# A change to a kernel

A Trainium2 kernel in raw Bass for eight cores. Each change is traced through the code before it is run; then its result is given, and at the end why.

## The inputs

From the reference program:

~~~python
D_MODEL = 1024
BATCH = 1
SEQ = 1024
DEPTH = 1
CHUNK = 64
N_META = 16
N_HEADS = 8
HEAD_DIM = 64
V_HEAD_DIM = 2 * HEAD_DIM
QK_COLS = N_HEADS * 2 * HEAD_DIM
ATTN_WIDTH = N_HEADS * V_HEAD_DIM
ROPE_DIMS = HEAD_DIM // 4
ROPE_THETA = 500000.0
Q_BLOCK = 128
NEG_INF = -1e30
CONV_WIDTH = D_MODEL
CONV_K = 31
SPLIT_IDX = [QK_COLS, 2 * QK_COLS, 2 * QK_COLS + ATTN_WIDTH,
             2 * QK_COLS + ATTN_WIDTH + 2 * CONV_WIDTH]
IN_COLS = 2 * QK_COLS + ATTN_WIDTH + 2 * CONV_WIDTH + 2 * D_MODEL
PEER_HEADS = 8
PEER_KEYS = 128
PEER_N = PEER_KEYS * PEER_KEYS
PEER_DKEY = 256
PEER_TOPK = 16
PEER_TOKEN_BLOCK = 128
LN_EPS = 1e-5
DEEPNORM_ALPHA = (2 * DEPTH) ** 0.25
DEEPNORM_BETA = (8 * DEPTH) ** -0.25
kernel_name = "hybrid_diffattn_conformer_peer_block"
~~~

The reference program's inputs, by name, type and shape, before any split over the cores:

~~~text
x: float32 [1, 1024, 1024]
meta: float32 [16, 1024]
ln_in_g: float32 [1024]
ln_in_b: float32 [1024]
w_in: float32 [1, 1024, 7168]
b_in: float32 [1, 7168]
lambda_q1: float32 [1, 64]
lambda_k1: float32 [1, 64]
lambda_q2: float32 [1, 64]
lambda_k2: float32 [1, 64]
subln_g: float32 [1, 128]
w_attn_proj: float32 [1, 1024, 1024]
dw_kernel: float32 [1, 31, 1024]
dw_bias: float32 [1, 1024]
conv_ln_g: float32 [1, 1024]
conv_ln_b: float32 [1, 1024]
w_conv_proj: float32 [1, 1024, 1024]
b_conv_proj: float32 [1, 1024]
w_out: float32 [1, 1024, 1024]
b_out: float32 [1, 1024]
ln1_g: float32 [1, 1024]
ln1_b: float32 [1, 1024]
peer_wq: float32 [1, 1024, 2048]
peer_subkeys: float32 [1, 8, 2, 128, 128]
peer_u: float32 [1, 16384, 1024]
peer_v: float32 [1, 16384, 1024]
ln2_g: float32 [1, 1024]
ln2_b: float32 [1, 1024]
~~~

## The kernel

This version passes the check below. Parts that the changes do not touch are left out, as marked.

~~~python
import math
import concourse.bass as bass
from concourse import mybir
F32 = mybir.dt.float32
F32R = mybir.dt.float32r
U32 = mybir.dt.uint32
ACT = mybir.ActivationFunctionType
ALU = mybir.AluOpType
AX = mybir.AxisListType
CORES = 8
P = 128
D = 1024
KD = D // P
T = 1024
M = 16
L = T + M
CHUNK = 64
HEADS = 8
HD = 64
ROT = HD // 8
TAPS = 31
PAD = TAPS - 1
K = 16
# ... lines 24 to 29 stand in the diff
LAM_INIT = 0.8 - 0.6 * math.exp(0.0)
LOWEST = -3.0e38
O_LIMIT = 1.6e18
MASKED = -1e30
OWN = PAD
META = PAD + T
COLS = PAD + L
C_QKV = 0
C_GLU = C_QKV + 12
C_QKV2 = C_GLU + 16
C_FILL = C_QKV2 + 12
FILL_GROUPS = [("gate", 0), ("gate", 1), ("conv", 0), ("gate", 2), ("conv", 1), ("gate", 3)]
C_ATTN = C_FILL + 4 * len(FILL_GROUPS)
C_OUT = C_ATTN + 8
C_QUERY = C_OUT + 8
C_U = C_QUERY + 16
C_V = C_U + 128
CHUNKS = C_V + 128
# ... lines 48 to 51 left out
BATCHES = P // BATCH
GATES = [36 + 5 * b // 2 for b in range(BATCHES)]
# ... lines 54 to 64 stand in the diff
        self.raw, self.hi, self.lo, self.landed, self.made = [], [], [], [], []
        self.raw_before, self.parts_before = [], []
# ... lines 67 to 82 left out
        self.eng, self.sem, self.n = eng, sem, 0
    def mark(self, ins):
        ins.then_inc(self.sem, 1)
        self.n += 1
        return self.n
    def then(self, ins):
        self.eng.wait_ge(self.sem, self.mark(ins))
def row(ap, n=P):
    return ap.rearrange("(o d) -> o d", o=1).to_broadcast([n, ap.shape[0]])
def tile_cols(t):
    if t == TILES - 1:
        return META, M
    return OWN + t * P, P
def encoder_block(nc, A, out):
    def sem(name):
        return nc.alloc_semaphore(name=name)
    base = 16512
    def place(name, shape, at, dt=F32):
        return nc.alloc_sbuf_tensor_at(name, shape, dt, offset=base + at)
    KB = 1024
    identity = place("identity", [P, P], 0)
    X = 512 + 64 * KB
    TAIL = X + 128 * KB
    HT = COLS * KD * 4
    KT = X + 2 * HT
    VA = KT + HALF * L * 4
    hT = place("hT", [P, 2, KD, COLS], X, F32R)
    hT_hi, hT_lo = hT[:, 0, :, :], hT[:, 1, :, :]
    kT = place("kT", [P, HALF, L], KT)
    v_sb = place("v_sb", [P, TILES, BANK], VA)
    W = VA + TILES * BANK * 4
    h_own = place("h_own", [P, D], W)
    UP = W + 4 * KB
    u_pad = place("u_pad", [P, KD, PAD + P], UP)
    YC = UP + KD * (PAD + P) * 4
    y_conv = place("y_conv", [P, KD, P], YC)
    MK = YC + 4 * KB
    kmask = place("kmask", [P, L], MK, F32R)
    PR = MK + L * 4
    prob = place("prob", [P, 2, L], PR)
    slot_at = [512 + 4 * KB * j for j in range(16)] + [TAIL + 4 * KB, TAIL + 8 * KB, VA, VA + 4 * KB, VA + 14 * KB, PR + 4 * KB]
    raw_slot = [place(f"raw{j}", [P, D], x) for j, x in enumerate(slot_at)]
    part_slot = [place(f"part{j}", [P, D], x, F32R) for j, x in enumerate(slot_at)]
    ring = Ring()
    WT = PR + 2 * L * 4
    wT = place("wT", [P, TILES, P], WT)
    QT = WT + TILES * P * 4
# ... lines 130 to 147 stand in the diff
    cd = [beside(f"cd{f}", KD + 4 + f) for f in range(2)]
    v_bias = [beside(f"v_bias{f}", KD + 6 + f) for f in range(2)]
# ... lines 150 to 153 left out
    y_tok = place("y_tok", [P, D], UP)
# ... lines 155 to 195 left out
    at = SM
    def small(name, shape, dt=F32):
        nonlocal at
        n = 4
        for x in shape[1:]:
            n *= x
        h = place(name, shape, at, dt)
        at += (n + 31) // 32 * 32
        return h
    cos_t = small("cos_t", [P, TILES, ROT])
    sin_t = small("sin_t", [P, TILES, ROT])
    taps = small("taps", [P, KD, TAPS])
    hmask = small("hmask", [P, PAD])
# ... lines 209 to 215 stand in the diff
    lam = small("lam", [P, 6])
    sub_g = small("sub_g", [P, 2])
    stats = small("stats", [P, 2, 6])
    mv = small("mv", [P, 2, 2])
    std = small("std", [P, 2, 2])
    negmax = small("negmax", [P, 2])
    sums = small("sums", [P, 2, 2])
    rr = small("rr", [P, 2, 2])
    o_ms = small("o_ms", [P, 5, HEADS])
# ... lines 225 to 230 stand in the diff
    first_in, rope_in, mask_in, param_in = sem("first_in"), sem("rope_in"), sem("mask_in"), sem("param_in")
    qkb_in, vb_in = sem("qkb_in"), sem("vb_in")
    x_first = [sem("x_first0"), sem("x_first1")]
    x_in = [sem("x_in0"), sem("x_in1")]
    x_used, ln_var, ln_std, ln_xn = sem("x_used"), sem("ln_var"), sem("ln_std"), sem("ln_xn")
    ln_tr, ln_hi, ln_lo = sem("ln_tr"), sem("ln_hi"), sem("ln_lo")
    chain, act_chain, eps_set = sem("chain"), sem("act_chain"), sem("eps_set")
# ... lines 238 to 244 stand in the diff
    y_tr, y_ev, y_var, y_std, y_hat = (sem("y_" + x) for x in ("tr", "ev", "var", "std", "hat"))
    z_tr, z_s, z_hi, z_lo = (sem("z_" + x) for x in ("tr", "s", "hi", "lo"))
    tgb_in, cdb_in, ga_ev, ga_th = (sem(x) for x in ("tgb_in", "cdb_in", "ga_ev", "ga_th"))
    o_small, o_var, o_std, o_norm = (sem("o_" + x) for x in ("small", "var", "std", "norm"))
# ... lines 249 to 257 left out
    ge, g_mm, g_ev = (sem(x) for x in ("ge", "g_mm", "g_ev"))
    hot_dve, hot_act, hot_bare = (sem(x) for x in ("hot_dve", "hot_act", "hot_bare"))
    vt, cf_done, ch, cl = sem("vt"), sem("cf_done"), sem("ch"), sem("cl")
    ln2_in, f_first, f_var, f_std = (sem(x) for x in ("ln2_in", "f_first", "f_var", "f_std"))
# ... lines 262 to 268 stand in the diff
            return A["weights"][C_OUT + OUT_ORDER[i - C_OUT]]
        if i < C_U:
            return A["weights"][i]
        return A["u"][i - C_U] if i < C_V else A["v"][i - C_V]
    def hi(i):
        return part_slot[ring.hi[i]][:, :]
    def lo(i):
# ... lines 276 to 279 left out
    S = [five[:, 0:L], five[:, 5 * BANK - L:5 * BANK]]
    REST = L - 2 * BANK
    KEY_RUNS = [[(0, BANK), (BANK, BANK), (2 * BANK, REST)], [(REST, BANK), (REST + BANK, BANK), (0, REST)]]
    W_AT = [(5, j * P) for j in range(4)] + [(6, P + j * P) for j in range(3)] + [(5, 0), (5, P)]
# ... lines 284 to 288 left out
    def half_tiles(bank, f, n=P):
        return PS[:, bank, :].rearrange("p (k c) -> p k c", k=4)[:, :, 0:n]
# ... lines 291 to 295 left out
    def meta_part(j, c0):
        return j == TILES - 1 and c0 == META
    def ln_bank(f):
        return 6 + f
    def scaled_by_act(b):
        return b % 3 != 2
    def batch_count(b):
# ... lines 303 to 310 stand in the diff
        first = qkv_first(half)
        if u == 0:
# ... lines 313 to 326 stand in the diff
            sp.dma_start(xin[:, 0, :], A["x"][0]).then_inc(x_first[0], 16)
# ... lines 328 to 335 stand in the diff
                    sp.wait_ge(used, ring.raw_before[i] + 1)
                sp.dma_start(raw(i), chunk_source(i)).then_inc(raw_in[ring.raw[i]], 16)
                if i == 1:
                    sp.dma_start(xin[:, 1, :], A["x"][1]).then_inc(x_first[1], 16)
# ... lines 340 to 348 left out
        def _(pool):
            for dst, src in ((cos_t[:, :, :], A["rope_cos"]), (sin_t[:, :, :], A["rope_sin"])):
                pool.dma_start(dst, src).then_inc(rope_in, 16)
            for j in range(2, TILES):
                pool.wait_ge(x_used, j - 1)
                if j < TILES - 1:
                    pool.dma_start(xin[:, j % 2, :], A["x"][j]).then_inc(x_in[j % 2], 16)
# ... lines 356 to 362 stand in the diff
                             (lamv[:, 0, :], row(A["lambda_q1"])), (lamv[:, 1, :], row(A["lambda_k1"])),
# ... lines 364 to 371 stand in the diff
                    pool.dma_start(half_row[:, :], row(A[name][g * BANK:g * BANK + BANK])).then_inc(count, 16)
            bias_rows(tg, "gate_bias", range(4), tgb_in)
# ... lines 374 to 379 left out
        def _(pe):
# ... lines 381 to 407 left out
            def turn(src, banks, count):
                for f in range(2):
                    for k in range(4):
                        ins = nc.tensor.transpose(PS[:, banks[f], k * P:k * P + P],
                                                  src[:, (4 * f + k) * P:(4 * f + k + 1) * P], identity[:, :])
                    ins.then_inc(count, 1)
# ... lines 414 to 459 left out
                return ins
            def qkv_unit(half, u):
# ... lines 462 to 475 stand in the diff
                    for e in range(2):
                        k = 2 * q + e
# ... lines 478 to 481 left out
                        ins = three(PS[0:n, bank, :], hT_hi[:, k, c0:c0 + n], hT_lo[:, k, c0:c0 + n],
                                    hi(c)[:, w], lo(c)[:, w], k == 0, k == KD - 1)
                    if one:
# ... lines 485 to 499 stand in the diff
                    r = slice(m * HD, m * HD + HD)
                    c, n = KEY_RUNS[m][i]
                    if at == 0:
                        nc.tensor.matmul(S[m][:, c:c + n], qT[r, h, :], kT[r, h, c:c + n], start=True, stop=False)
                        return
# ... lines 505 to 510 stand in the diff
                run(0, 2, 1, at_rest)
                for i in range(2):
# ... lines 513 to 546 left out
            for half in range(2):
                if half == 0:
                    pe.wait_ge(ln_lo, 2)
# ... lines 550 to 576 stand in the diff
                ahead = AHEAD[half]
# ... lines 578 to 718 left out
        def _(act):
            made = 0
            def high(upto):
                nonlocal made
                for i in range(made, min(upto, CHUNKS)):
                    if i in WHOLE:
                        continue
                    act.wait_ge(raw_in[ring.raw[i]], ring.landed[i])
                    if ring.parts_before[i] is not None:
                        act.wait_ge(used, ring.parts_before[i] + 1)
                    nc.scalar.activation(hi(i), raw(i), ACT.Copy).then_inc(hi_made, 1)
                made = max(made, min(upto, CHUNKS))
            c = Chain(act, act_chain)
            def ln_moments(j):
# ... lines 733 to 740 left out
                nc.scalar.activation(std[0:n, u, 1:2], square, ACT.Sqrt, bias=eps[0:n, :],
                                     scale=1.0 / D).then_inc(ln_std, 1)
            def root(j):
                act.wait_ge(ln_var, j + 1)
                n, u = LN_ROWS[j], j % 2
                nc.scalar.activation(std[0:n, u, 1:2], std[0:n, u, 0:1], ACT.Sqrt).then_inc(ln_std, 1)
            def high_ln(j):
# ... lines 748 to 755 stand in the diff
                    act.wait_ge(turned, f + 1)
                    nc.scalar.activation(dst[:, 4 * f:4 * f + 4, :], half_tiles(banks[f], f), ACT.Copy,
                                         scale=scale).then_inc(count, 1)
            def glu_out(j):
                act.wait_ge(glu_sum, 2 * j + 1)
                nc.scalar.activation(glu_t[:, j % 2, :], glu_t[:, j % 2, :], ACT.Tanh,
                                     scale=0.5).then_inc(glu_ev, 1)
            taken = 0
            def tap_products(upto):
                nonlocal taken
                for x in range(taken, min(upto, 2 * TAPS)):
                    if fused(x):
                        continue
                    k, q = divmod(x, 2)
                    if k >= 2:
                        act.wait_ge(conv_done, 2 * (k - 2) + q + 1)
                    for y in range(4):
                        j = 4 * q + y
                        src = u_pad[:, j, k:k + P]
                        if k == 0:
                            ins = nc.scalar.activation(y_conv[:, j, :], src, ACT.Identity, bias=chan[:, 2, j:j + 1],
                                                       scale=taps[:, j, 0:1])
                        else:
                            ins = nc.scalar.activation(prod[q][:, y, :], src, ACT.Copy, scale=taps[:, j, k:k + 1])
                    ins.then_inc(tap_done, 1)
                taken = max(taken, min(upto, 2 * TAPS))
# ... lines 782 to 784 left out
            high(2)
            root(1)
# ... lines 787 to 800 stand in the diff
                qkv_done(act, half, u)
                nc.scalar.activation(v_sb[0:n, t, :], PS[0:n, unit_bank(u), :],
                                     ACT.Copy).then_inc(v_meta if t == TILES - 1 else v_ev, 1)
# ... lines 804 to 831 left out
            def squares(f):
                act.wait_ge(o_biased, f + 1)
                nc.scalar.activation(o_sq[:, 1, :, :], o_all[:, f * HALF:f * HALF + HALF, :], ACT.Square,
                                     scale=2.0 ** -70).then_inc(o_small, 1)
            for half in range(2):
                first = qkv_first(half)
                fill = C_FILL if half else C_GLU
# ... lines 839 to 845 stand in the diff
                            ln_moments(u + 2)
                    if u == 0:
# ... lines 848 to 877 stand in the diff
                if half:
                    for f in range(2):
                        act.wait_ge(z_tr, f + 1)
                        for k in range(4 * f, 4 * f + 4):
                            ins = nc.scalar.activation(z[:, k, :], PS[:, 5 + f, (k % 4) * P:(k % 4 + 1) * P], ACT.Silu,
                                                       bias=chan[:, 4, k:k + 1], scale=chan[:, 3, k:k + 1])
                        ins.then_inc(z_s, 1)
                for h in range(HALF):
                    g = half * HALF + h
                    if half == 0:
                        glu_out(2 * h)
                    high(fill + 4 * h + AHEAD[half] + 6)
                    act.wait_ge(at_o, g)
                    weights_copy(g, range(2))
                    if h + 1 < HALF:
                        exp_map(half, h + 1, 0)
                    weights_copy(g, [2])
                    if h + 1 < HALF:
# ... lines 896 to 1005 left out
        def _(dve):
            c = Chain(dve, chain)
            made = 0
            def low(upto):
                nonlocal made
                for i in range(made, min(upto, CHUNKS)):
                    if i in WHOLE:
                        continue
                    dve.wait_ge(hi_made, ring.made[i])
                    nc.vector.tensor_tensor(lo(i), raw(i), hi(i).bitcast(F32),
                                            ALU.subtract).then_inc(lo_made, 1)
                made = max(made, min(upto, CHUNKS))
            def moments(x, n, u, count):
                nc.vector.bn_stats(stats[0:n, 0, :], x[0:n, 0:BANK])
                c.then(nc.vector.bn_stats(stats[0:n, 1, :], x[0:n, BANK:D]))
                variance(n, u, count)
# ... lines 1022 to 1024 left out
            def norm(j):
# ... lines 1026 to 1039 left out
                nc.vector.scalar_tensor_tensor(dst, dst, std[0:n, u, 1:2], ln_b[0:n, :], ALU.mult,
                                               ALU.add).then_inc(ln_xn, 1)
            def low_ln(j):
                for f in range(2):
                    dve.wait_ge(ln_hi, 2 * j + f + 1)
# ... lines 1045 to 1054 stand in the diff
                    k = slice(4 * f, 4 * f + 4)
                    dve.wait_ge(high_made, f + 1)
# ... lines 1057 to 1078 left out
            def add_taps(upto):
                nonlocal taken
                for x in range(taken, min(upto, 2 * TAPS)):
                    k, q = divmod(x, 2)
                    if k >= 2:
                        dve.wait_ge(conv_done, 2 * (k - 2) + q + 1)
                    if fused(x):
                        for j in range(4 * q, 4 * q + 4):
                            ins = nc.vector.scalar_tensor_tensor(y_conv[:, j, :], u_pad[:, j, k:k + P],
                                                                 taps[:, j, k:k + 1], y_conv[:, j, :], ALU.mult,
                                                                 ALU.add)
                    else:
                        dve.wait_ge(tap_done, len([z for z in range(x + 1) if not fused(z)]))
                        y = y_conv[:, 4 * q:4 * q + 4, :]
                        ins = nc.vector.tensor_tensor(y, y, prod[q][:, :, :], ALU.add)
                    ins.then_inc(conv_done, 1)
# ... lines 1095 to 1130 stand in the diff
                for m in range(2):
                    nc.vector.tensor_reduce(negmax[:, m:m + 1], S[m], AX.X, ALU.max, negate=True).then_inc(at_mx, 1)
# ... lines 1133 to 1163 left out
            for half in range(2):
                first = qkv_first(half)
                fill = C_FILL if half else C_GLU
                if half == 1:
                    dve.wait_ge(u_done, KD)
                    nc.vector.tensor_tensor(u_pad[:, :, 0:PAD], u_pad[:, :, 0:PAD],
                                            hmask[:, :].unsqueeze(1).to_broadcast([P, KD, PAD]),
                                            ALU.mult).then_inc(u_masked, 1)
                    dve.wait_ge(at_tr, 3 * HALF)
                low(first + 6)
# ... lines 1174 to 1223 stand in the diff
                        maxima(half, h + 1)
                    if half == 0:
# ... lines 1226 to 1467 left out
    for half in range(2):
# ... lines 1469 to 1502 left out
    for core in range(CORES):
        order = [core] + [x for x in range(CORES) if x != core]
        flat = frames.reshape(T, D)
        before = flat[core * P - PAD:core * P] if core else np.concatenate([meta[:PAD - M], meta])
# ... lines 1507 to 1534 left out
~~~

## The check

Each version is built for the chip and then run in the instruction-level simulator with its race detector on. The run must end, and the outputs must be finite and agree with the reference within bounds. A version can fail by a data race, a semaphore race, a deadlock, NaN or inf, wrong values, a read of memory that it has not written, or a refusal by the build. The simulator fills memory that was never written with NaN and refuses most reads of bytes that still belong to an earlier tile.

## Change 1, to the kernel above

~~~diff
--- before.py
+++ after.py
@@ -24,6 +24,8 @@
 KEYS = 128
 HALF = 4
 TILES = T // P + 1
+TURNED = HD + 2 * ROT
+KEY_BLOCKS = [(0, 348), (348, 346), (694, 346)]
 BANK = 512
 LN_EPS = 1e-5
 ALPHA = 2.0 ** 0.25
@@ -54,11 +56,13 @@
 COEFS = 120
 WHOLE = [C_ATTN + x for x in (0, 1, 4, 5)] + [C_OUT + x for x in (4, 5, 6, 7)] + list(range(C_U + SEARCH + 4, C_U + SEARCH + 34))
 BATCHES = P // BATCH
-RUNS = [0, C_ATTN, C_U, C_V]
-SPOTS = [(0, 1, 2, 3, 10, 11, 12, 13, 14, 15), (0, 1, 2, 3, 10, 11, 12, 13, 14, 15, 18, 19, 20, 21),
+RUNS = [0, C_FILL, C_ATTN, C_U, C_V]
+SPOTS = [(0, 1, 2, 3, 10, 11, 12), (0, 1, 2, 3, 10, 11, 12, 13, 14, 15),
+         (0, 1, 2, 3, 10, 11, 12, 13, 14, 15, 18, 19, 20, 21),
          (0, 1, 2, 3, 10, 11, 12, 13, 14), (0, 1, 2, 3, 10, 11, 12, 13, 14, 16, 17)]
-HIGHS = [(4, 5, 6, 7, 8, 9)] * 2 + [(4, 5, 6, 7, 8)] * 2
-LENT = {16: C_V - 1, 17: C_V - 1, 18: C_FILL + 16, 19: C_FILL + 16, 20: C_FILL + 16, 21: C_FILL + 16}
+HIGHS = [(4, 5, 6, 7, 8, 9)] * 3 + [(4, 5, 6, 7, 8)] * 2
+ROPE_SLOTS = (13, 14, 15)
+LENT = {13: C_FILL - 1, 14: C_FILL - 1, 15: C_FILL - 1, 16: C_V - 1, 17: C_V - 1, 18: C_FILL + 16, 19: C_FILL + 16, 20: C_FILL + 16, 21: C_FILL + 16}
 SLOTS = 22
 class Ring:
     def __init__(self):
@@ -130,18 +134,23 @@
     qT = place("qT", [P, HALF, P], QT)
     o_all = place("o_all", [P, HEADS, P], QT + 2 * KB)
     SM = QT + 6 * KB + 64
-    xin = place("xin", [P, 2, D], VA)
-    xn = place("xn", [P, 2, D], VA + 8 * KB)
+    xin = place("xin", [P, 2, D], KT)
+    xn = place("xn", [P, 2, D], KT + 8 * KB)
     ln_g = place("ln_g", [P, D], UP)
     ln_b = place("ln_b", [P, D], UP + 4 * KB)
-    k_tok = place("k_tok", [P, 2, BANK], PR)
-    rot = place("rot", [P, 4, 8, ROT], PR + 4 * KB)
+    q_rows = place("q_rows", [P, BANK], WT + 2 * KB)
+    rot = place("rot", [P, 4, 8, ROT], PR + 7 * KB)
+    cos_cols = place("cos_cols", [P, TILES, TURNED], PR)
+    sin_cols = place("sin_cols", [P, TILES, TURNED], PR + TILES * TURNED * 4)
+    rope_c = place("rope_c", [P, L], slot_at[13])
+    rope_s = place("rope_s", [P, L], slot_at[13] + L * 4)
+    k_swap = [place("k_swap0", [P, L], WT), place("k_swap1", [P, L], PR)]
     glu_t = place("glu_t", [P, 2, PAD + P], YC)
     glu_a = place("glu_a", [P, 2, PAD + P], YC + 1280)
     glu_parts = place("glu_parts", [P, 2, PAD + P], YC + 2560)
     prod = [place("prod0", [P, 4, P], PR + 5 * KB), place("prod1", [P, 4, P], QT + 4 * KB)]
     mask_raw = place("mask_raw", [P, L], QT + 2 * KB)
-    qk_bias = place("qk_bias", [P, D], WT)
+    q_bias = place("q_bias", [P, BANK], WT)
     def beside(name, r):
         return place(name, [P, BANK], (X + r * COLS * 4 + 640 + 31) // 32 * 32)
     tg = [beside(f"tg{g}", KD + g) for g in range(4)]
@@ -209,7 +218,7 @@
     lamv = small("lamv", [P, 4, HD])
     qsel = small("qsel", [P, P], F32R)
     metaT = small("metaT", [P, KD, 3 * M], F32R)
-    lamp = place("lamp", [P, 2, HD], PR + 4 * KB)
+    lamp = place("lamp", [P, 2, HD], PR + 6 * KB)
     qsel_raw = place("qsel_raw", [P, P], YC + 3200)
     at = TAIL + 13 * KB + 512
     chan = small("chan", [P, 5, KD])
@@ -225,6 +234,7 @@
     iota = small("iota", [P, KEYS])
     eps = small("eps", [P, 1])
     ln_sum = small("ln_sum", [P, 2, 3])
+    k_bias = small("k_bias", [P, 2, HALF])
     PS = nc.alloc_psum_tensor("ps", [P, 8, BANK], F32)
     raw_in = [sem(f"raw_in{j}") for j in range(SLOTS)]
     hi_made, lo_made, used = sem("hi_made"), sem("lo_made"), sem("used")
@@ -238,7 +248,12 @@
     halved, mask_made, lam_sum, lam_exp = sem("halved"), sem("mask_made"), sem("lam_sum"), sem("lam_exp")
     glu_copied, glu_sum, glu_ev, u_done, u_masked = sem("glu_copied"), sem("glu_sum"), sem("glu_ev"), sem("u_done"), sem("u_masked")
     tap_done, conv_done = sem("tap_done"), sem("conv_done")
-    pj, qk_ev, qk_rope, tk, tk_ev, v_ev, v_meta = (sem(x) for x in ("pj", "qk_ev", "qk_rope", "tk", "tk_ev", "v_ev", "v_meta"))
+    pj, q_ev, q_rope, q_tr, q_turned, v_ev, v_meta = (sem(x) for x in ("pj", "q_ev", "q_rope", "q_tr", "q_turned",
+                                                                      "v_ev", "v_meta"))
+    tab_cols, tab_tr, tab_made = sem("tab_cols"), sem("tab_tr"), sem("tab_made")
+    kj, k_ev, k_clear, k_rope = sem("kj"), sem("k_ev"), sem("k_clear"), sem("k_rope")
+    swap_in = [sem("swap_in0"), sem("swap_in1")]
+    kb_in = sem("kb_in")
     at_s, at_mx, at_ex, at_rr, at_mix = (sem("at_" + x) for x in ("s", "mx", "ex", "rr", "mix"))
     at_rest = sem("at_rest")
     at_tr, at_wt, at_o, at_oev = (sem("at_" + x) for x in ("tr", "wt", "o", "oev"))
@@ -262,7 +277,11 @@
     f_done, f_out = sem("f_done"), sem("f_out")
     ATTN_ORDER = (2, 3, 0, 1, 6, 7, 4, 5)
     OUT_ORDER = (0, 1, 4, 5, 2, 3, 6, 7)
+    QKV_ORDER = (0, 1, 2, 3, 8, 9, 10, 11, 4, 5, 6, 7)
     def chunk_source(i):
+        for first in (C_QKV, C_QKV2):
+            if first <= i < first + 12:
+                return A["weights"][first + QKV_ORDER[i - first]]
         if C_ATTN <= i < C_OUT:
             return A["weights"][C_ATTN + ATTN_ORDER[i - C_ATTN]]
         if C_OUT <= i < C_QUERY:
@@ -303,8 +322,8 @@
         return len([x for x in range(b + 1) if scaled_by_act(x) == scaled_by_act(b)])
     def fused(x):
         return x % 8 in (3, 6)
-    def taps_until(u):
-        return 4 * u if u <= TILES else 4 * TILES + 5 * (u - TILES)
+    def taps_until(step):
+        return 4 * step if step <= TILES else 4 * TILES + 11 * (step - TILES)
     def qkv_first(half):
         return C_QKV2 if half else C_QKV
     def qkv_done(eng, half, u):
@@ -313,14 +332,19 @@
             eng.wait_ge(used, first + 4)
         elif u == TILES:
             eng.wait_ge(used, first + 8)
-        elif u == 2 * TILES:
-            eng.wait_ge(used, first + 12)
         else:
-            eng.wait_ge(pj, half * 16 + (u if u < TILES else u - 1))
+            eng.wait_ge(pj, half * (TILES - 1) + u)
+    def key_done(eng, half, h):
+        if h == HALF - 1:
+            eng.wait_ge(used, qkv_first(half) + 12)
+        else:
+            eng.wait_ge(kj, half * (HALF - 1) + h + 1)
+    def key_bank(h):
+        return 5 if h % 2 else 2
     def unit_bank(u):
-        return 5 if u == 2 * TILES else u % 4
+        return u % 4
     def unit_tile(u):
-        return 0 if u == 0 else (u - 1) % TILES
+        return 0 if u == 0 else u - 1
     with nc.Block() as block:
         @block.sync
         def _(sp):
@@ -328,8 +352,11 @@
             for dst, src in ((ln_g[:, :], row(A["ln_in_g"])), (ln_b[:, :], row(A["ln_in_b"])),
                              (identity[:, :], A["identity"])):
                 sp.dma_start(dst, src).then_inc(first_in, 16)
+            in_rope = min(i for i in range(CHUNKS) if ring.raw[i] in ROPE_SLOTS)
             in_values = min(i for i in range(CHUNKS) if ring.raw[i] >= 18)
             for i in range(CHUNKS):
+                if i == in_rope:
+                    sp.wait_ge(k_rope, 2 * HALF)
                 if i == in_values:
                     sp.wait_ge(at_o, HEADS)
                 if ring.raw_before[i] is not None:
@@ -356,7 +383,7 @@
                 else:
                     pool.dma_start(xin[0:PAD + M, j % 2, :], A["halo_meta"]).then_inc(x_in[j % 2], 16)
                 if j == 2:
-                    pool.dma_start(qk_bias[:, :], row(A["qk_bias"][0])).then_inc(qkb_in, 16)
+                    pool.dma_start(q_bias[:, :], row(A["qk_bias"][0, 0:BANK])).then_inc(qkb_in, 16)
             for dst, src in ((mask_raw[:, :], A["kmask"]), (qsel_raw[:, :], A["qsel"])):
                 pool.dma_start(dst, src).then_inc(mask_in, 16)
             for dst, src in ((chan[:, :, :], A["chan"]), (taps[:, :, :], A["taps"]), (hmask[:, :], A["hmask"]),
@@ -364,8 +391,23 @@
                              (lamv[:, 2, :], row(A["lambda_q2"])), (lamv[:, 3, :], row(A["lambda_k2"])),
                              (sub_g[:, 0:1], A["subln_col"]), (iota[:, :], A["iota"])):
                 pool.dma_start(dst, src).then_inc(param_in, 16)
+            for half in range(2):
+                pool.dma_start(k_bias[:, half, :], A["qk_bias"][half, BANK:D].rearrange("(h p) -> p h", p=P),
+                               allow_slow_non_contiguous=True).then_inc(kb_in, 16)
+            def swap_pairs(half):
+                pool.wait_ge(k_clear, half + 1)
+                for h in range(HALF):
+                    g = half * HALF + h
+                    pool.wait_ge(k_ev, g + 1)
+                    if h >= 2:
+                        pool.wait_ge(k_rope, g - 1)
+                    for at in (0, HD):
+                        for a, b in ((at, at + ROT), (at + ROT, at)):
+                            pool.dma_start(k_swap[h % 2][a:a + ROT, :], kT[b:b + ROT, h, :]).then_inc(swap_in[h % 2], 16)
+            swap_pairs(0)
             pool.wait_ge(at_o, HALF)
-            pool.dma_start(qk_bias[:, :], row(A["qk_bias"][1])).then_inc(qkb_in, 16)
+            pool.dma_start(q_bias[:, :], row(A["qk_bias"][1, 0:BANK])).then_inc(qkb_in, 16)
+            swap_pairs(1)
             pool.wait_ge(used, C_FILL)
             def bias_rows(dst, name, halves, count):
                 for g, half_row in zip(halves, dst):
@@ -462,14 +504,12 @@
                 t = unit_tile(u)
                 c0, n = tile_cols(t)
                 bank = unit_bank(u)
-                first = qkv_first(half) + (0 if u == 0 else 4 if u <= TILES else 8)
-                one = u in (0, TILES, 2 * TILES)
-                if u == 2 * TILES:
-                    pe.wait_ge(tk_ev, (half + 1) * 10)
-                elif u >= 4 + 10:
-                    pe.wait_ge(v_ev, half * TILES + u - 13)
-                elif u >= 4:
-                    pe.wait_ge(qk_ev, half * 10 + u - 3)
+                first = qkv_first(half) + (0 if u == 0 else 4)
+                one = u in (0, TILES)
+                if u == 4:
+                    pe.wait_ge(q_ev, half + 1)
+                elif u > 4:
+                    pe.wait_ge(v_ev, half * TILES + u - 4)
                 for q in range(4):
                     c = first + q
                     pe.wait_ge(lo_made, ring.made[c])
@@ -485,15 +525,48 @@
                         ins.then_inc(used, 1)
                 if not one:
                     ins.then_inc(pj, 1)
-            def turn_qk(half, u):
-                _, n = tile_cols(unit_tile(u))
-                pe.wait_ge(qk_rope, half * 10 + u + 1)
-                if u >= 2:
-                    pe.wait_ge(tk_ev, half * 10 + u - 1)
+            def turn_query_rows(half):
+                pe.wait_ge(q_rope, half + 1)
                 for h in range(HALF):
-                    ins = nc.tensor.transpose(PS[:, 4 + u % 2, h * P:h * P + n], k_tok[0:n, u % 2, h * P:h * P + P],
-                                              identity[0:n, 0:n])
-                ins.then_inc(tk, 1)
+                    ins = nc.tensor.transpose(PS[:, 4, h * P:h * P + P], q_rows[:, h * P:h * P + P], identity[:, :])
+                ins.then_inc(q_tr, 1)
+            def turn_tables():
+                pe.wait_ge(tab_cols, 2)
+                pe.wait_ge(q_turned, 1)
+                pe.wait_ge(v_ev, 6)
+                for i, cols in enumerate((cos_cols, sin_cols)):
+                    for t in range(TILES):
+                        n = tile_cols(t)[1]
+                        bank, at = (2, i * M) if t == TILES - 1 else (4 + 2 * i + t // 4, t % 4 * P)
+                        ins = nc.tensor.transpose(PS[0:TURNED, bank, at:at + n], cols[0:n, t, :], identity[0:n, 0:n])
+                ins.then_inc(tab_tr, 1)
+            def key_unit(half, h):
+                if h == 0:
+                    pe.wait_ge(v_ev, half * TILES + 7)
+                    pe.wait_ge(q_turned, half + 1)
+                    pe.wait_ge(tab_made, 1)
+                elif h == 1:
+                    if half:
+                        pe.wait_ge(at_oev, HALF)
+                        pe.wait_ge(glu_copied, 2 * KD)
+                else:
+                    pe.wait_ge(k_ev, half * HALF + h - 1)
+                for q in range(4):
+                    c = qkv_first(half) + 8 + q
+                    if h == 0:
+                        pe.wait_ge(lo_made, ring.made[c])
+                    for e in range(2):
+                        k = 2 * q + e
+                        w = slice(e * BANK + h * P, e * BANK + h * P + P)
+                        for x, (part, rows) in enumerate(((hi, hT_hi), (hi, hT_lo), (lo, hT_hi))):
+                            for i, (c0, n) in enumerate(KEY_BLOCKS):
+                                ins = nc.tensor.matmul(PS[:, key_bank(h) + i, 0:n], part(c)[:, w],
+                                                       rows[:, k, OWN + c0:OWN + c0 + n],
+                                                       start=k == 0 and x == 0, stop=k == KD - 1 and x == 2)
+                    if h == HALF - 1:
+                        ins.then_inc(used, 1)
+                if h < HALF - 1:
+                    ins.then_inc(kj, 1)
             def scores(half, h):
                 g = half * HALF + h
                 def run(m, i, at, last):
@@ -505,6 +578,7 @@
                     ins = nc.tensor.matmul(S[m][:, c:c + n], qsel[r, :], kmask[r, c:c + n], start=False, stop=True)
                     if last is not None:
                         ins.then_inc(last, 1)
+                pe.wait_ge(k_rope, g + 1)
                 if h:
                     pe.wait_ge(at_ex, 2 * g)
                 run(0, 2, 0, None)
@@ -550,27 +624,31 @@
                 else:
                     pe.wait_ge(at_ex, 2 * HALF)
                     pe.wait_ge(at_wt, 3 * HALF)
-                for u in range(2 * TILES + 1):
+                for u in range(TILES + 1):
                     if half == 0 and 1 <= u <= TILES:
                         if u < TILES:
                             turn_ln(u)
                         pe.wait_ge(ln_lo, 2 * u)
+                        if u == TILES:
+                            turn_tables()
                     qkv_unit(half, u)
-                    if half == 1 and u == 2 * TILES - 1:
+                    if u == 1:
+                        turn_query_rows(half)
+                for h in range(HALF):
+                    key_unit(half, h)
+                    if half == 1 and h == 2:
                         pe.wait_ge(conv_done, 2 * (TAPS - 1))
-                        pe.wait_ge(at_oev, HALF)
-                        pe.wait_ge(glu_copied, 2 * KD)
-                        turn(y_conv[:, :, :].rearrange("p k t -> p (k t)"), (6, 7), y_tr)
-                    if 1 <= u <= 10:
-                        turn_qk(half, u - 1)
-                pe.wait_ge(v_ev, (half + 1) * TILES - 1)
+                        pe.wait_ge(v_ev, 2 * TILES)
+                        turn(y_conv[:, :, :].rearrange("p k t -> p (k t)"), (0, 1), y_tr)
+                pe.wait_ge(v_ev, (half + 1) * TILES)
+                pe.wait_ge(k_ev, half * HALF + 3)
                 if half == 0:
-                    pe.wait_ge(ln_lo, 2 * TILES)
                     pe.wait_ge(mask_made, 2)
+                else:
+                    pe.wait_ge(y_ev, 2)
                 scores(half, 0)
-                pe.wait_ge(v_ev, (half + 1) * TILES)
+                pe.wait_ge(k_ev, half * HALF + 4)
                 if half == 1:
-                    pe.wait_ge(y_ev, 2)
                     pe.wait_ge(y_hat, 1)
                     turn(y_tok, (5, 6), z_tr)
                 fill = branch_piece if half else glu_piece
@@ -748,8 +826,10 @@
                 for f in range(2):
                     act.wait_ge(ln_tr, 2 * j + f + 1)
                     for r0, n, c0 in ln_cols(j):
-                        dst = metaT[:, 4 * f:4 * f + 4, 0:M] if meta_part(j, c0) else hT_hi[:, 4 * f:4 * f + 4, c0:c0 + n]
-                        ins = nc.scalar.activation(dst, half_tiles(ln_bank(f), f)[:, :, r0:r0 + n], ACT.Copy)
+                        rows = half_tiles(ln_bank(f), f)[:, :, r0:r0 + n]
+                        if meta_part(j, c0):
+                            nc.scalar.activation(metaT[:, 4 * f:4 * f + 4, 0:M], rows, ACT.Copy)
+                        ins = nc.scalar.activation(hT_hi[:, 4 * f:4 * f + 4, c0:c0 + n], rows, ACT.Copy)
                     ins.then_inc(ln_hi, 1)
             def high_turned(dst, banks, turned, count, scale=1.0, halves=range(2)):
                 for f in halves:
@@ -787,14 +867,32 @@
             high(4)
             act.wait_ge(eps_set, 1)
             ln_moments(2)
-            def qk_copy(half, u):
-                c0, n = tile_cols(unit_tile(u))
-                act.wait_ge(tk, half * 10 + u + 1)
-                src = half_tiles(4 + u % 2, 0, n)
-                if u == 0:
-                    nc.scalar.activation(qT[:, :, :], src, ACT.Copy, scale=HD ** -0.5).then_inc(tk_ev, 1)
-                else:
-                    nc.scalar.activation(kT[:, :, c0 - OWN:c0 - OWN + n], src, ACT.Copy).then_inc(tk_ev, 1)
+            def query_rows_copy(half):
+                act.wait_ge(q_tr, half + 1)
+                nc.scalar.activation(qT[:, :, :], half_tiles(4, 0), ACT.Copy, scale=HD ** -0.5).then_inc(q_turned, 1)
+            def table_cols(i, tab, cols, sign):
+                act.wait_ge(rope_in, 32)
+                act.wait_ge(eps_set, 2)
+                for at in (0, HD):
+                    nc.scalar.activation(cols[:, :, at:at + ROT], tab[:, :, :], ACT.Copy, scale=sign)
+                    ins = nc.scalar.activation(cols[:, :, at + ROT:at + 2 * ROT], tab[:, :, :], ACT.Copy)
+                ins.then_inc(tab_cols, 1)
+            def table_copy():
+                act.wait_ge(tab_tr, 1)
+                for i, tab in enumerate((rope_c, rope_s)):
+                    nc.scalar.activation(tab[0:TURNED, 0:T],
+                                         PS[0:TURNED, 4 + 2 * i:6 + 2 * i, :].rearrange("p b c -> p (b c)"), ACT.Copy)
+                    ins = nc.scalar.activation(tab[0:TURNED, T:L], PS[0:TURNED, 2, i * M:i * M + M], ACT.Copy)
+                ins.then_inc(tab_made, 1)
+            def key_copy(half, h):
+                key_done(act, half, h)
+                if half == 0 and h == 0:
+                    act.wait_ge(kb_in, 32)
+                b, n = key_bank(h), KEY_BLOCKS[1][1]
+                bias = k_bias[:, half, h:h + 1]
+                nc.scalar.activation(kT[:, h, 0:L - 2 * n], PS[:, b, 0:L - 2 * n], ACT.Identity, bias=bias)
+                nc.scalar.activation(kT[:, h, L - 2 * n:L].rearrange("p (b c) -> p b c", b=2), PS[:, b + 1:b + 3, 0:n],
+                                     ACT.Identity, bias=bias).then_inc(k_ev, 1)
             def v_copy(half, u):
                 t = unit_tile(u)
                 _, n = tile_cols(t)
@@ -839,7 +937,7 @@
                 if half:
                     act.wait_ge(u_masked, 1)
                 high(first + 6)
-                for u in range(2 * TILES + 1):
+                for u in range(TILES + 1):
                     if half == 0 and 1 <= u < TILES:
                         high_ln(u)
                         if u + 2 < TILES:
@@ -848,30 +946,41 @@
                         high(first + 10)
                     if u == TILES:
                         high(first + 12)
-                    if u == TILES + 3:
-                        high(fill + 2)
-                    if 1 <= u <= 10:
-                        qk_copy(half, u - 1)
-                    if half == 1 and u == 2 * TILES:
-                        for f in range(2):
-                            act.wait_ge(y_tr, f + 1)
-                            nc.scalar.activation(y_tok[:, f * BANK:f * BANK + BANK], PS[:, 6 + f, :],
-                                                 ACT.Copy).then_inc(y_ev, 1)
-                    if u >= 10:
-                        v_copy(half, u)
+                    if u == 1:
+                        query_rows_copy(half)
+                    if u >= 2:
+                        v_copy(half, u - 1)
                     if half:
                         tap_products(taps_until(u))
-                    elif u == TILES + 2:
+                    elif u == 5:
+                        table_cols(0, cos_t, cos_cols, 1.0)
+                    elif u == 6:
+                        table_cols(1, sin_t, sin_cols, -1.0)
+                    elif u == TILES:
+                        table_copy()
+                for h in range(HALF):
+                    if h == 0:
+                        v_copy(half, TILES)
+                    if h == 1:
+                        high(fill + 2)
+                    if half:
+                        tap_products(taps_until(TILES + 1 + h))
+                        if h == HALF - 1:
+                            for f in range(2):
+                                act.wait_ge(y_tr, f + 1)
+                                nc.scalar.activation(y_tok[:, f * BANK:f * BANK + BANK], PS[:, f, :],
+                                                     ACT.Copy).then_inc(y_ev, 1)
+                            act.wait_ge(y_var, 1)
+                            nc.scalar.activation(std[:, 0, 1:2], std[:, 0, 0:1], ACT.Sqrt).then_inc(y_std, 1)
+                    elif h == 1:
                         act.wait_ge(mask_in, 32)
                         nc.scalar.activation(kmask[:, :], mask_raw[:, :], ACT.Copy).then_inc(mask_made, 1)
                         nc.scalar.activation(qsel[:, :], qsel_raw[:, :], ACT.Copy).then_inc(mask_made, 1)
-                if half == 0:
-                    act.wait_ge(lam_sum, 1)
-                    nc.scalar.activation(lam[:, 0:2], lam[:, 0:2], ACT.Exp).then_inc(lam_exp, 1)
-                    act.wait_ge(halved, 1)
-                else:
-                    act.wait_ge(y_var, 1)
-                    nc.scalar.activation(std[:, 0, 1:2], std[:, 0, 0:1], ACT.Sqrt).then_inc(y_std, 1)
+                    elif h == 2:
+                        act.wait_ge(lam_sum, 1)
+                        nc.scalar.activation(lam[:, 0:2], lam[:, 0:2], ACT.Exp).then_inc(lam_exp, 1)
+                        act.wait_ge(halved, 1)
+                    key_copy(half, h)
                 high(fill + 4)
                 exp_map(half, 0, 0)
                 exp_map(half, 0, 1)
@@ -1045,10 +1154,11 @@
                     for r0, n, c0 in ln_cols(j):
                         ks = slice(4 * f, 4 * f + 4)
                         src, dst = hT_hi[:, ks, c0:c0 + n], hT_lo[:, ks, c0:c0 + n]
+                        rows = half_tiles(ln_bank(f), f)[:, :, r0:r0 + n]
                         if meta_part(j, c0):
-                            src, dst = metaT[:, ks, 0:M], metaT[:, ks, 2 * M:3 * M]
-                        ins = nc.vector.tensor_tensor(dst, half_tiles(ln_bank(f), f)[:, :, r0:r0 + n],
-                                                      src.bitcast(F32), ALU.subtract)
+                            nc.vector.tensor_tensor(metaT[:, ks, 2 * M:3 * M], rows, metaT[:, ks, 0:M].bitcast(F32),
+                                                    ALU.subtract)
+                        ins = nc.vector.tensor_tensor(dst, rows, src.bitcast(F32), ALU.subtract)
                     ins.then_inc(ln_lo, 1)
             def low_turned(dst, high_part, banks, high_made, count, scale, halves=range(2)):
                 for f in halves:
@@ -1095,36 +1205,49 @@
                 taken = max(taken, min(upto, 2 * TAPS))
             nc.vector.memset(eps[:, :], LN_EPS).then_inc(eps_set, 1)
             nc.vector.memset(metaT[:, :, M:2 * M].bitcast(F32), 0.0)
+            nc.vector.memset(cos_cols[:, :, :], 1.0)
+            nc.vector.memset(sin_cols[:, :, :], 0.0).then_inc(eps_set, 1)
             norm(0)
             low(1)
             low_ln(0)
             low(2)
             norm(1)
             low(4)
-            def qk_out(half, u):
-                t = unit_tile(u)
-                _, n = tile_cols(t)
-                done = half * 10 + u
-                qkv_done(dve, half, u)
-                if u >= 2:
-                    dve.wait_ge(tk, done - 1)
-                bias = qk_bias[0:n, (0 if u == 0 else BANK):(BANK if u == 0 else D)]
-                x = k_tok[0:n, u % 2, :]
-                if t == TILES - 1:
-                    c.then(nc.vector.tensor_tensor(x, PS[0:n, u % 4, :], bias, ALU.add))
-                    nc.vector.tensor_tensor(x, PS[2 * M:3 * M, u % 4, :], x, ALU.add).then_inc(qk_ev, 1)
-                else:
-                    nc.vector.tensor_tensor(x, PS[0:n, u % 4, :], bias, ALU.add).then_inc(qk_ev, 1)
-                dve.wait_ge(qk_ev, done + 1)
-                dve.wait_ge(qk_rope, done)
+            def query_rows(half):
+                qkv_done(dve, half, 0)
+                x = q_rows[:, :]
+                nc.vector.tensor_tensor(x, PS[:, 0, :], q_bias[:, :], ALU.add).then_inc(q_ev, 1)
+                dve.wait_ge(q_ev, half + 1)
                 xm = x.rearrange("p (x d) -> p x d", d=HD)
                 r1, r2 = xm[:, :, 0:ROT], xm[:, :, ROT:2 * ROT]
-                cs, sn = (y[0:n, t, :].unsqueeze(1).to_broadcast([n, 8, ROT]) for y in (cos_t, sin_t))
+                cs, sn = (y[:, 0, :].unsqueeze(1).to_broadcast([P, 8, ROT]) for y in (cos_t, sin_t))
                 for j, (a, b) in enumerate(((r1, cs), (r2, sn), (r2, cs), (r1, sn))):
-                    ins = nc.vector.tensor_tensor(rot[0:n, j, :, :], a, b, ALU.mult)
+                    ins = nc.vector.tensor_tensor(rot[:, j, :, :], a, b, ALU.mult)
                 c.then(ins)
-                nc.vector.tensor_tensor(r1, rot[0:n, 0, :, :], rot[0:n, 1, :, :], ALU.subtract)
-                nc.vector.tensor_tensor(r2, rot[0:n, 2, :, :], rot[0:n, 3, :, :], ALU.add).then_inc(qk_rope, 1)
+                nc.vector.tensor_tensor(r1, rot[:, 0, :, :], rot[:, 1, :, :], ALU.subtract)
+                nc.vector.tensor_tensor(r2, rot[:, 2, :, :], rot[:, 3, :, :], ALU.add).then_inc(q_rope, 1)
+            def clear_swaps(half):
+                dve.wait_ge(q_turned, half + 1)
+                if half == 0:
+                    dve.wait_ge(tab_tr, 1)
+                else:
+                    dve.wait_ge(at_o, HALF)
+                nc.vector.memset(k_swap[0][0:TURNED, :], 0.0)
+                nc.vector.memset(k_swap[1][0:TURNED, :], 0.0).then_inc(k_clear, 1)
+            def rotate_swapped(half, h):
+                dve.wait_ge(swap_in[h % 2], 64 * (2 * half + h // 2 + 1))
+                x = k_swap[h % 2][0:TURNED, :]
+                return c.mark(nc.vector.tensor_tensor(x, x, rope_s[0:TURNED, :], ALU.mult))
+            def rotate_keys(half, h):
+                keys = kT[0:TURNED, h, :]
+                return c.mark(nc.vector.tensor_tensor(keys, keys, rope_c[0:TURNED, :], ALU.mult))
+            def rotate_sum(half, h, made):
+                keys = kT[0:TURNED, h, :]
+                dve.wait_ge(chain, made)
+                nc.vector.tensor_tensor(keys, keys, k_swap[h % 2][0:TURNED, :], ALU.add).then_inc(k_rope, 1)
+            def rotate(half, h):
+                rotate_swapped(half, h)
+                rotate_sum(half, h, rotate_keys(half, h))
             def maxima(half, h):
                 g = half * HALF + h
                 dve.wait_ge(at_s, 2 * g + 2)
@@ -1174,50 +1297,64 @@
                 low(first + 8)
                 dve.wait_ge(qkb_in, 16 * (half + 1))
                 dve.wait_ge(rope_in, 32)
-                for u in range(2 * TILES + 1):
+                for u in range(TILES + 1):
                     if half == 0 and 1 <= u < TILES:
                         if u + 1 < TILES:
                             norm(u + 1)
                         low_ln(u)
+                    if u == 0:
+                        query_rows(half)
                     if u == 1:
                         low(first + 10)
                     if u == TILES:
                         low(first + 12)
-                    if u == TILES + 3:
-                        low(fill + 2)
-                    if u <= TILES:
-                        qk_out(half, u)
                     if half:
                         add_taps(taps_until(u))
-                    if half == 1 and u == 2 * TILES:
-                        dve.wait_ge(y_ev, 2)
-                        moments(y_tok, P, 0, y_var)
-                        dve.wait_ge(y_std, 1)
-                        c.then(nc.vector.reciprocal(std[:, 0, 1:2], std[:, 0, 1:2]))
-                        nc.vector.tensor_scalar(y_tok[:, :], y_tok[:, :], mv[:, 0, 0:1], std[:, 0, 1:2], ALU.subtract,
-                                                ALU.mult).then_inc(y_hat, 1)
-                if half == 0:
-                    dve.wait_ge(param_in, 9 * 16)
-                    c.then(nc.vector.tensor_tensor(lamp[:, :, :], lamv[:, 0:4:2, :], lamv[:, 1:4:2, :], ALU.mult))
-                    nc.vector.tensor_reduce(lam[:, 0:2], lamp[:, :, :], AX.X, ALU.add).then_inc(lam_sum, 1)
-                    nc.vector.tensor_scalar(taps[:, :, :], taps[:, :, :], 0.5, None, ALU.mult).then_inc(halved, 1)
-                    nc.vector.tensor_scalar(sub_g[:, 1:2], sub_g[:, 0:1], 1.0 - LAM_INIT, None, ALU.mult)
-                    dve.wait_ge(lam_exp, 1)
-                    c.then(nc.vector.tensor_tensor(lam[:, 2:3], lam[:, 0:1], lam[:, 1:2], ALU.subtract))
-                    c.then(nc.vector.tensor_scalar(lam[:, 3:4], lam[:, 2:3], LAM_INIT, None, ALU.add))
-                    nc.vector.tensor_scalar(lam[:, 5:6], lam[:, 3:4], -1.0, None, ALU.mult)
-                    c.then(nc.vector.tensor_scalar(lam[:, 4:5], lam[:, 3:4], -1.0, 1.0, ALU.mult, ALU.add))
-                dve.wait_ge(v_meta, half + 1)
-                v_rest = v_sb[0:M, TILES - 1, :]
-                nc.vector.tensor_tensor(v_rest, PS[2 * M:3 * M, unit_bank(2 * TILES), :], v_rest, ALU.add).then_inc(v_ev, 1)
+                for h in range(HALF):
+                    if h == 0:
+                        clear_swaps(half)
+                        if half == 0:
+                            dve.wait_ge(tab_made, 1)
+                        dve.wait_ge(v_meta, half + 1)
+                        v_rest = v_sb[0:M, TILES - 1, :]
+                        nc.vector.tensor_tensor(v_rest, PS[2 * M:3 * M, unit_bank(TILES), :], v_rest,
+                                                ALU.add).then_inc(v_ev, 1)
+                    else:
+                        rotate(half, h - 1)
+                    if h == 1:
+                        low(fill + 2)
+                    if half:
+                        add_taps(taps_until(TILES + 1 + h))
+                        if h == HALF - 1:
+                            dve.wait_ge(y_ev, 2)
+                            moments(y_tok, P, 0, y_var)
+                            dve.wait_ge(y_std, 1)
+                            c.then(nc.vector.reciprocal(std[:, 0, 1:2], std[:, 0, 1:2]))
+                            nc.vector.tensor_scalar(y_tok[:, :], y_tok[:, :], mv[:, 0, 0:1], std[:, 0, 1:2], ALU.subtract,
+                                                    ALU.mult).then_inc(y_hat, 1)
+                    elif h == 1:
+                        dve.wait_ge(param_in, 9 * 16)
+                        c.then(nc.vector.tensor_tensor(lamp[:, :, :], lamv[:, 0:4:2, :], lamv[:, 1:4:2, :], ALU.mult))
+                        nc.vector.tensor_reduce(lam[:, 0:2], lamp[:, :, :], AX.X, ALU.add).then_inc(lam_sum, 1)
+                        nc.vector.tensor_scalar(taps[:, :, :], taps[:, :, :], 0.5, None, ALU.mult).then_inc(halved, 1)
+                        nc.vector.tensor_scalar(sub_g[:, 1:2], sub_g[:, 0:1], 1.0 - LAM_INIT, None, ALU.mult)
+                    elif h == 3:
+                        dve.wait_ge(lam_exp, 1)
+                        c.then(nc.vector.tensor_tensor(lam[:, 2:3], lam[:, 0:1], lam[:, 1:2], ALU.subtract))
+                        c.then(nc.vector.tensor_scalar(lam[:, 3:4], lam[:, 2:3], LAM_INIT, None, ALU.add))
+                        nc.vector.tensor_scalar(lam[:, 5:6], lam[:, 3:4], -1.0, None, ALU.mult)
+                        c.then(nc.vector.tensor_scalar(lam[:, 4:5], lam[:, 3:4], -1.0, 1.0, ALU.mult, ALU.add))
                 maxima(half, 0)
                 if half == 0:
                     glu_add(0)
                 low(fill + 3)
+                rotate_swapped(half, HALF - 1)
                 if half == 0:
                     glu_add(1)
+                made_keys = rotate_keys(half, HALF - 1)
                 low(fill + 4)
                 mix(half, 0)
+                rotate_sum(half, HALF - 1, made_keys)
                 for h in range(HALF):
                     low(fill + 4 * h + AHEAD[half] + 4)
                     if h + 1 < HALF:
~~~

### Trace

1. The hunks, in order.
 - Constants: TURNED = 64+16 = 80; KEY_BLOCKS covers 348+346+346 = 1040 = L.
 - Ring: a new run at C_FILL; runs before it lose slots 13–15, and LENT gives them back after C_FILL-1.
 - Buffers: xin/xn move to KT; q_rows and q_bias lie in WT; rot, lamp, cos_cols and sin_cols in PR; rope_c/rope_s in slots 13–15; k_swap0 at WT, k_swap1 at PR.
 - k_bias and new semaphores are added; QKV_ORDER puts values before keys.
 - Helpers: taps_until, qkv_done, key_done, key_bank and unit_bank change.
 - SP: `sp.wait_ge(k_rope, 2 * HALF)` before the first chunk in slots 13–15.
 - Pool: k_bias loads and `swap_pairs`.
 - PE: units 0–9, query and table transposes, transposed `key_unit`, and k_rope waits in `scores`.
 - ACT: meta rows also enter hT; table copies; `key_copy`; new loop.
 - DVE: `query_rows`, `clear_swaps`, the rotations; head 3's rotation moves past `maxima(half, 0)`.

2. Sizes. kT takes 4·1040·4 = 16640 bytes, and xin+xn take 16384, so they fit. cos_cols is 9·80·4 = 2880 bytes and sin_cols ends at PR+5760. lamp is PR+6144..6656 and rot PR+7168..8192, inside prob's 8320. rope_c and rope_s need 8320 bytes of slots 13–15's 12288. q_rows ends at WT+4096, inside wT's 4608.

3. Are the unit counts right? Per half, u=0 increments used by 4, u=1..8 give pj 8 times, and u=9 gives used 4 more. `qkv_done` asks pj ≥ 8·half+u, or used ≥ first+4 or first+8. Keys give kj three times and used four more at h=3, matching `key_done`.

4. PSUM reuse for units. Unit 4 reuses bank 0 after q_ev; unit 9 uses bank 1 and waits v_ev ≥ 9·half+5, which is unit 5's copy. `turn_tables` uses banks 4–7 and 2: bank 4 is closed by q_turned, bank 2 (unit 6) by v_ev 6, and banks 6–7 by ln_lo 18, waited just before it.

5. PSUM reuse for keys. key 0 takes banks 2–4, with v_ev 7, q_turned and tab_made waited. key 1 takes 5–7 under the same tab_made in half 0, and at_oev and glu_copied in half 1. Heads 2 and 3 wait k_ev 1 and 2 of the half. y goes to banks 0 and 1 after v_ev 18. Scores use banks 0–4 after v_ev 9 and k_ev 3, plus y_ev 2 in half 1. No collision is left here.

6. Operands and first writes. `key_copy` reads PSUM[0:348] and two runs of 346, total 1040, with a [P,1] bias guarded by kb_in 32. cos_cols and sin_cols are memset before eps_set 2, and ACT fills rows 0–15 and 64–79 afterwards. `clear_swaps` zeroes all 80 rows before k_clear, and the Pool waits for k_clear. No read of unwritten bytes appears.

7. Is the rotation arithmetic right? Swapped rows at..at+8 take rows at+8..at+16 and conversely; the sin rows are -sin then +sin, and other rows have cos 1 and sin 0. That gives x1·cos − x2·sin and x2·cos + x1·sin. Four DMAs of 16 give 64 per head, and swap_in[h%2] wants 64·(2·half+h//2+1): 64, 64, 128, 128 in half 0. Reuse of a swap buffer waits k_rope ≥ g-1. Every DMA of a pair must finish before the wait, so sharing one semaphore is harmless.

8. WT lifetime in half 1: the q_bias load waits at_o 4, so wT has been consumed; q_rows is written after qkb_in 32, which follows that load. k_swap0 is cleared after q_turned, so the query transposes have read q_rows. Head 2, the last user of k_swap0, is rotated in the h=3 trip before `maxima(half, 0)`. WT is clean.

9. PR lifetime: what writes PR while head 3 lives in k_swap1? Head 3 has h%2 = 1, so k_swap1 = PR..PR+4160. prob is [P,2,L] at PR, so its map 0 is exactly those bytes. In the new order DVE runs `maxima(half, 0)`, then `rotate_swapped(half, HALF - 1)`, `rotate_keys`, `mix(half, 0)`, and only then `rotate_sum(half, HALF - 1, made_keys)`, which reads k_swap1.

10. Meanwhile ACT runs `key_copy(half, 3)`, `high(fill + 4)`, `exp_map(half, 0, 0)`, `exp_map(half, 0, 1)`. The body of `exp_map` is left out. However, `pe.wait_ge(at_ex, 2 * g)` frees S for the next head on the exps alone, with no at_mix, so the exponentials must leave PSUM; prob is the SBUF pair of that shape. Its map 0 then falls on k_swap1.

11. Does a line order them? In half 0, scores(0) needs k_rope 1, k_ev 3, v_ev 9 and mask_made; none covers head 3's swap. at_mx comes from `maxima`, before `rotate_swapped(3)`. So the exp is free to write while the four swap DMAs for head 3 land and while DVE multiplies k_swap1 in place. The Pool waits only for k_ev 4 and k_rope 2 before those DMAs.

12. Could a hidden wait in `exp_map` close it? A wait for head 3's k_rope (4 in half 0) would be circular: that increment is in `rotate_sum`, after `mix(half, 0)`, which consumes the exponentials. With the printed order, `rotate_sum` must read k_swap1 after exp map 0 has been produced. The overlap is therefore present on every schedule, and on the unordered side it is a write against a write as well.

13. Remaining place: SP's stall for k_rope 8. ACT wants C_FILL+0..3 before head 3 of half 1 is summed. If one of these had a raw slot among 13–15, a cycle would close. The ring's choice is left out, so this stays open; half 0's overlap precedes it anyway.

14. Weighing: counts, banks and table layout hold. The fault is k_swap1 sharing PR with prob while head 3's rotation is deferred past the first exponentials. Values would also be damaged, but the unordered accesses by Pool's DMA, DVE and ACT to the same SBUF bytes should be reported first, in half 0. A data race is the forecast.

Verdict before the run: it fails with a data race (chance of passing: 8 in 100).

### Result

The version failed with a data race.

~~~text
RaceCondition: Single-core race (core 0)
WRITE(prob_57) without proper synchronization with prior op WRITE(k_swap1_116) that updates swap_in1 to 80, but this WRITE only waited on swap_in1 >= 64. The prior op is SDMA packets on SWDGE queue 0 (qPoolDynamic) engines 0,1,2,3,4,5,6,7 (#35 on engine 0).
Prior Instruction I-969 :  PL DMACopy wait:S[k_rope]>=2 out=[dt.float32@k_swap1_116_set:[[1040, 8], [1, 1040]]] in=[dt.float32@kT_51_set+36400:[[4160, 8], [1, 1040]]] queue=qPoolDynamic mode=Copy oob_is_err=True cce_op=AluOpType.bypass single_packet=False ant_dge_precooked=False  update:S[swap_in1]+=16
Current Instruction I-5854 : ACT Activation wait:S[at_mix]>=0 out=[dt.float32@prob_57_set:[[2080, 128], [1, 1040]], dt.float32@sums_196_set:[[4, 128], [1, 1]]] in=[dt.float32@ps_set:[[4096, 128], [1, 1040]], dt.float32@negmax_195_set:[[2, 128], [1, 1]], 1, 0] func=ActivationFunctionType.Exp  update:S[at_ex]++1
~~~

## Trying a fix

Steps 9 to 11 found it. Count 80 on `swap_in1` is head 3's first swap DMA in half 0, issued after `k_rope>=2`; 64 covers only head 1. The Exp into `prob` waits `at_mix>=0` and is ordered only after head 1's swaps, so head 3 must be summed before it.

~~~diff
--- before.py
+++ after.py
@@ -983,4 +983,5 @@
                     key_copy(half, h)
                 high(fill + 4)
+                act.wait_ge(k_rope, (half + 1) * HALF)
                 exp_map(half, 0, 0)
                 exp_map(half, 0, 1)
@@ -1345,15 +1346,13 @@
                         nc.vector.tensor_scalar(lam[:, 5:6], lam[:, 3:4], -1.0, None, ALU.mult)
                         c.then(nc.vector.tensor_scalar(lam[:, 4:5], lam[:, 3:4], -1.0, 1.0, ALU.mult, ALU.add))
+                rotate(half, HALF - 1)
                 maxima(half, 0)
                 if half == 0:
                     glu_add(0)
                 low(fill + 3)
-                rotate_swapped(half, HALF - 1)
                 if half == 0:
                     glu_add(1)
-                made_keys = rotate_keys(half, HALF - 1)
                 low(fill + 4)
                 mix(half, 0)
-                rotate_sum(half, HALF - 1, made_keys)
                 for h in range(HALF):
                     low(fill + 4 * h + AHEAD[half] + 4)
~~~

The Exp now follows `k_rope` 4 or 8, hence the four swap DMAs and all three DVE operations on `k_swap1`. No cycle arises: head 3 needs only `k_ev` and the previous swap's `k_rope`, both reached before ACT waits. SP's `k_rope` 8 no longer depends on `low(fill + 4)`. The left-out ring could still give C_FILL or its successor a rope slot and deadlock, and a hidden second race remains possible; passing is likelier than not. Chance of passing: 80 in 100.

The patched version passed the check.

The pass confirms that no race or deadlock remains in the simulator; it was not run on a chip. The patch cures the fault and gives up the deferral of head 3's rotation past the first `maxima`. Neither the added ACT wait nor the moved rotation was tested alone. "all three DVE operations on `k_swap1`" is false: `rotate_keys` touches `kT`. "needs only `k_ev`" is too narrow: before that rotation DVE also waits for `lam_exp` in half 0, and for `y_ev` and `y_std` in half 1.

## Why change 1 failed

The code's placement decides the case: two names on one address range need an order, here a wait, from the last use of one to the first write of the other.

Before the change PR held `k_tok`. DVE finished its writes before `maxima`, and PE issued the transposes that read it before `scores(half, 0)`, so the scores and maxima stood between `k_tok` and the exponentials.

A chip could give wrong values too: the Trainium skill's architecture page says the engines run in parallel and synchronize only through semaphores, so head 3's swapped key rows or the probabilities could be overwritten.

The trace in hindsight. The forecast was right. Steps 9 to 11 decided it, and the message bears them out.

Step 6 is false in "ACT fills rows 0–15 and 64–79": the slices `at:at + ROT` and `at + ROT:at + 2 * ROT` are on the last axis of `cos_cols` and `sin_cols`, so they are columns, which become rows after the transpose.

Step 10 inferred the unprinted `exp_map`; the message shows its Exp from PSUM into `prob`. Step 12's "on every schedule" rests on the left-out body of `mix`.

Step 13's doubt is settled only in part. The patched version keeps the SP wait on `k_rope` 8 and ends, but it sums head 3 before `low(fill + 4)`, so its pass does not test the failing version's order.

To carry over. When a change defers the last use of a scratch buffer past the step that releases another engine, check every other name placed on those bytes and find a wait that follows the last use before that engine's first write.
